# Gated delta-rule state loop: half-height (64-partition) matmuls replaced by full 128-partition matmuls with zero-padded operands

A Trainium2 kernel in Tile, reviewed for correctness before it was run.

## The reference

~~~python
import math
import jax, jax.numpy as jnp
from jax import lax
import numpy as np
D_MODEL = 2048
BATCH = 1
SEQ = 512
DEPTH = 1
N_DN_HEADS = 6
DN_HEAD_DIM = 128
DN_WIDTH = N_DN_HEADS * DN_HEAD_DIM
DN_QKV_WIDTH = 3 * DN_WIDTH
DN_CONV = 4
DN_CHUNK = 64
DT_MIN = 0.001
DT_MAX = 0.1
N_SWA_HEADS = 6
N_SWA_KV = 2
SWA_HEAD_DIM = 128
SWA_WIDTH = N_SWA_HEADS * SWA_HEAD_DIM
SWA_KV_WIDTH = N_SWA_KV * SWA_HEAD_DIM
WINDOW = 128
SWA_BLOCK = 128
MEM_LEN = 256
N_MEM_HEADS = 4
MEM_HEAD_DIM = 128
MEM_WIDTH = N_MEM_HEADS * MEM_HEAD_DIM
N_BUCKETS = 32
MAX_DISTANCE = 128
N_BRANCHES = 3
D_FF = 4 * D_MODEL
EPS = 1e-6
IN_SIZES = [DN_QKV_WIDTH, DN_WIDTH, N_DN_HEADS, N_DN_HEADS,
            SWA_WIDTH, SWA_KV_WIDTH, SWA_KV_WIDTH, MEM_WIDTH, N_BRANCHES * D_MODEL]
IN_WIDTH = sum(IN_SIZES)
IN_SPLITS = [int(v) for v in np.cumsum(IN_SIZES[:-1])]
kernel_name = "hybrid_gdn_swa_memxattn_layer"
def rms_norm(x, w, eps=EPS):
    xf = x.astype(jnp.float32)
    y = xf * lax.rsqrt(jnp.mean(xf * xf, axis=-1, keepdims=True) + eps)
    return (y * w.astype(jnp.float32)).astype(x.dtype)
def l2_norm(x, eps=EPS):
    xf = x.astype(jnp.float32)
    return xf * lax.rsqrt(jnp.sum(xf * xf, axis=-1, keepdims=True) + eps)
def causal_depthwise_conv(x, w):
    k = w.shape[0]
    return lax.conv_general_dilated(
        x, w[:, None, :].astype(x.dtype), window_strides=(1,), padding=[(k - 1, 0)],
        dimension_numbers=("NWC", "WIO", "NWC"), feature_group_count=x.shape[-1])
def t5_bucket(dist):
    n = jnp.maximum(dist, 0)
    max_exact = N_BUCKETS // 2
    nf = jnp.maximum(n, 1).astype(jnp.float32)
    large = max_exact + (jnp.log(nf / max_exact) / math.log(MAX_DISTANCE / max_exact)
                         * (N_BUCKETS - max_exact)).astype(jnp.int32)
    large = jnp.minimum(large, N_BUCKETS - 1)
    return jnp.where(n < max_exact, n, large)
def gated_delta_rule(q, k, v, beta, g):
    B, S, H, DK = q.shape
    DV = v.shape[-1]
    C = DN_CHUNK
    NC = S // C
    def chunks(t):
        return t.reshape(B, NC, C, H, -1).transpose(0, 3, 1, 2, 4)
    q, k, v = chunks(q), chunks(k), chunks(v)
    beta = beta.reshape(B, NC, C, H).transpose(0, 3, 1, 2)
    G = jnp.cumsum(g.reshape(B, NC, C, H).transpose(0, 3, 1, 2), axis=-1)
    idx = jnp.arange(C)
    strict = idx[:, None] > idx[None, :]
    incl = idx[:, None] >= idx[None, :]
    dG = G[..., :, None] - G[..., None, :]
    decay_strict = jnp.exp(jnp.where(strict, dG, -jnp.inf))
    decay_incl = jnp.exp(jnp.where(incl, dG, -jnp.inf))
    kk = jnp.einsum("bhnid,bhnjd->bhnij", k, k)
    a_mat = jnp.eye(C, dtype=jnp.float32) + beta[..., None] * kk * decay_strict
    rhs = jnp.concatenate([v * beta[..., None], k * (beta * jnp.exp(G))[..., None]], axis=-1)
    sol = lax.linalg.triangular_solve(a_mat, rhs, left_side=True, lower=True, unit_diagonal=True)
    u, w = sol[..., :DV], sol[..., DV:]
    p = jnp.einsum("bhnid,bhnjd->bhnij", q, k) * decay_incl
    qg = q * jnp.exp(G)[..., None]
    kd = k * jnp.exp(G[..., -1:] - G)[..., None]
    gc = jnp.exp(G[..., -1])
    xs = (jnp.moveaxis(u, 2, 0), jnp.moveaxis(w, 2, 0), jnp.moveaxis(p, 2, 0),
          jnp.moveaxis(qg, 2, 0), jnp.moveaxis(kd, 2, 0), jnp.moveaxis(gc, 2, 0))
    def step(state, inp):
        u_c, w_c, p_c, qg_c, kd_c, gc_c = inp
        delta = u_c - jnp.einsum("bhcd,bhdv->bhcv", w_c, state)
        o_c = jnp.einsum("bhcd,bhdv->bhcv", qg_c, state) + jnp.einsum("bhij,bhjv->bhiv", p_c, delta)
        state = gc_c[..., None, None] * state + jnp.einsum("bhcd,bhcv->bhdv", kd_c, delta)
        return state, o_c
    s0 = jnp.zeros((B, H, DK, DV), jnp.float32)
    _, o = lax.scan(step, s0, xs)
    return o.transpose(1, 0, 3, 2, 4).reshape(B, S, H, DV)
def sliding_window_attention(q, k, v, sinks, rel_bias):
    B, S, HQ, D = q.shape
    HKV = k.shape[2]
    G = HQ // HKV
    L = SWA_BLOCK
    NB = S // L
    qb = q.reshape(B, NB, L, HKV, G, D)
    def windows(t):
        tp = jnp.pad(t, ((0, 0), (L, 0), (0, 0), (0, 0))).reshape(B, NB + 1, L, HKV, D)
        return jnp.concatenate([tp[:, :-1], tp[:, 1:]], axis=2)
    kw, vw = windows(k), windows(v)
    logits = jnp.einsum("bnqhgd,bnkhd->bnhgqk", qb, kw).astype(jnp.float32) * (D ** -0.5)
    qi = jnp.arange(L)[:, None]
    kj = jnp.arange(2 * L)[None, :]
    dist = qi - kj + L
    bias = rel_bias[t5_bucket(dist)].astype(jnp.float32)
    bias = bias.transpose(2, 0, 1).reshape(HKV, G, L, 2 * L)
    key_pos = jnp.arange(NB)[:, None, None] * L + kj[None] - L
    valid = (dist >= 0) & (dist < WINDOW) & (key_pos >= 0)
    logits = jnp.where(valid[None, :, None, None], logits + bias, -jnp.inf)
    sink = jnp.broadcast_to(sinks.astype(jnp.float32).reshape(HKV, G, 1, 1), logits.shape[:-1] + (1,))
    probs = jax.nn.softmax(jnp.concatenate([logits, sink], axis=-1), axis=-1)[..., :-1]
    out = jnp.einsum("bnhgqk,bnkhd->bnqhgd", probs.astype(v.dtype), vw)
    return out.reshape(B, S, HQ * D)
def memory_cross_attention(q, k, v):
    B, S, H, D = q.shape
    logits = jnp.einsum("bshd,bmhd->bhsm", q, k).astype(jnp.float32) * (D ** -0.5)
    probs = jax.nn.softmax(logits, axis=-1)
    return jnp.einsum("bhsm,bmhd->bshd", probs.astype(v.dtype), v).reshape(B, S, H * D)
def setup_inputs(seed: int = 0) -> dict:
    key = jax.random.key(seed)
    ks = jax.random.split(key, 24)
    f32 = jnp.float32
    L = DEPTH
    def nrm(k, shape, scale):
        return jax.random.normal(k, shape, f32) * scale
    def gain(k, shape):
        return 1.0 + 0.02 * jax.random.normal(k, shape, f32)
    dt = jnp.exp(jax.random.uniform(ks[23], (L, N_DN_HEADS), f32, math.log(DT_MIN), math.log(DT_MAX)))
    return {
        "x": nrm(ks[0], (BATCH, SEQ, D_MODEL), 1.0),
        "mem": nrm(ks[1], (BATCH, MEM_LEN, D_MODEL), 1.0),
        "attn_norm_w": gain(ks[2], (L, D_MODEL)),
        "w_in": nrm(ks[3], (L, D_MODEL, IN_WIDTH), D_MODEL ** -0.5),
        "dn_conv_w": nrm(ks[4], (L, DN_CONV, DN_QKV_WIDTH), DN_CONV ** -0.5),
        "dn_A_log": jnp.log(jax.random.uniform(ks[5], (L, N_DN_HEADS), f32, 1.0, 16.0)),
        "dn_dt_bias": dt + jnp.log(-jnp.expm1(-dt)),
        "dn_out_norm_w": gain(ks[6], (L, DN_HEAD_DIM)),
        "swa_q_norm_w": gain(ks[7], (L, SWA_HEAD_DIM)),
        "swa_k_norm_w": gain(ks[8], (L, SWA_HEAD_DIM)),
        "swa_sinks": nrm(ks[9], (L, N_SWA_HEADS), 0.5),
        "rel_bias": nrm(ks[10], (N_BUCKETS, N_SWA_HEADS), 0.5),
        "mem_norm_w": gain(ks[11], (L, D_MODEL)),
        "w_mem_kv": nrm(ks[12], (L, D_MODEL, 2 * MEM_WIDTH), D_MODEL ** -0.5),
        "xq_norm_w": gain(ks[13], (L, MEM_HEAD_DIM)),
        "xk_norm_w": gain(ks[14], (L, MEM_HEAD_DIM)),
        "p_dn": nrm(ks[15], (L, DN_WIDTH, D_MODEL), DN_WIDTH ** -0.5),
        "p_swa": nrm(ks[16], (L, SWA_WIDTH, D_MODEL), SWA_WIDTH ** -0.5),
        "p_mem": nrm(ks[17], (L, MEM_WIDTH, D_MODEL), MEM_WIDTH ** -0.5),
        "w_out": nrm(ks[18], (L, D_MODEL, D_MODEL), D_MODEL ** -0.5),
        "mlp_norm_w": gain(ks[19], (L, D_MODEL)),
        "w_mlp_up": nrm(ks[20], (L, D_MODEL, D_FF), D_MODEL ** -0.5),
        "w_mlp_down": nrm(ks[21], (L, D_FF, D_MODEL), D_FF ** -0.5),
    }
def reference(x, mem, attn_norm_w, w_in, dn_conv_w, dn_A_log, dn_dt_bias, dn_out_norm_w,
              swa_q_norm_w, swa_k_norm_w, swa_sinks, rel_bias, mem_norm_w, w_mem_kv,
              xq_norm_w, xk_norm_w, p_dn, p_swa, p_mem, w_out, mlp_norm_w, w_mlp_up, w_mlp_down):
    B, S, _ = x.shape
    M = mem.shape[1]
    f32 = jnp.float32
    for l in range(DEPTH):
        h = rms_norm(x, attn_norm_w[l])
        proj = h @ w_in[l]
        dn_qkv, dn_z, dn_b, dn_a, sq, sk, sv, mq, gate_logits = jnp.split(proj, IN_SPLITS, axis=-1)
        qkv = jax.nn.silu(causal_depthwise_conv(dn_qkv, dn_conv_w[l]))
        q_dn, k_dn, v_dn = jnp.split(qkv, 3, axis=-1)
        q_dn = l2_norm(q_dn.reshape(B, S, N_DN_HEADS, DN_HEAD_DIM)) * (DN_HEAD_DIM ** -0.5)
        k_dn = l2_norm(k_dn.reshape(B, S, N_DN_HEADS, DN_HEAD_DIM))
        v_dn = v_dn.reshape(B, S, N_DN_HEADS, DN_HEAD_DIM).astype(f32)
        beta = jax.nn.sigmoid(dn_b.astype(f32))
        g = -jnp.exp(dn_A_log[l].astype(f32)) * jax.nn.softplus(dn_a.astype(f32) + dn_dt_bias[l].astype(f32))
        o_dn = gated_delta_rule(q_dn, k_dn, v_dn, beta, g)
        z = dn_z.reshape(B, S, N_DN_HEADS, DN_HEAD_DIM).astype(f32)
        o_dn = (rms_norm(o_dn, dn_out_norm_w[l]) * jax.nn.silu(z)).astype(x.dtype).reshape(B, S, DN_WIDTH)
        q_s = rms_norm(sq.reshape(B, S, N_SWA_HEADS, SWA_HEAD_DIM), swa_q_norm_w[l])
        k_s = rms_norm(sk.reshape(B, S, N_SWA_KV, SWA_HEAD_DIM), swa_k_norm_w[l])
        v_s = sv.reshape(B, S, N_SWA_KV, SWA_HEAD_DIM)
        o_swa = sliding_window_attention(q_s, k_s, v_s, swa_sinks[l], rel_bias)
        mkv = rms_norm(mem, mem_norm_w[l]) @ w_mem_kv[l]
        mk, mv = jnp.split(mkv, 2, axis=-1)
        q_m = rms_norm(mq.reshape(B, S, N_MEM_HEADS, MEM_HEAD_DIM), xq_norm_w[l])
        k_m = rms_norm(mk.reshape(B, M, N_MEM_HEADS, MEM_HEAD_DIM), xk_norm_w[l])
        v_m = mv.reshape(B, M, N_MEM_HEADS, MEM_HEAD_DIM)
        o_mem = memory_cross_attention(q_m, k_m, v_m)
        gates = jax.nn.sigmoid(gate_logits.astype(f32)).astype(x.dtype).reshape(B, S, N_BRANCHES, D_MODEL)
        merged = (gates[:, :, 0] * (o_dn @ p_dn[l])
                  + gates[:, :, 1] * (o_swa @ p_swa[l])
                  + gates[:, :, 2] * (o_mem @ p_mem[l]))
        x = x + merged @ w_out[l]
        h2 = rms_norm(x, mlp_norm_w[l])
        x = x + jnp.square(jax.nn.relu(h2 @ w_mlp_up[l])) @ w_mlp_down[l]
    return x
_first_inputs = setup_inputs
def setup_inputs(seed=0):
    import zlib
    import numpy as np
    out = dict(_first_inputs(seed))
    spreads = {}
    factors = {'attn_norm_w': 4.684,
     'dn_A_log': 2.955,
     'dn_out_norm_w': 8.0,
     'swa_q_norm_w': 8.0,
     'swa_k_norm_w': 8.0,
     'swa_sinks': 8.0,
     'mem_norm_w': 8.0,
     'xq_norm_w': 8.0,
     'xk_norm_w': 8.0,
     'mlp_norm_w': 3.331}
    for name, (base, spread) in spreads.items():
        noise = np.random.default_rng([zlib.crc32(name.encode()), seed]).standard_normal(out[name].shape)
        drawn = base * np.exp(spread * noise) if base else spread * noise
        out[name] = __import__('jax').numpy.asarray(drawn.astype(out[name].dtype))
    for name, factor in factors.items():
        out[name] = (out[name] * factor).astype(out[name].dtype)
    return out
_drawn_inputs = setup_inputs
def setup_inputs(seed=0):
    import zlib
    import numpy as np
    out = dict(_drawn_inputs(seed))
    spreads = {}
    factors = {'dn_out_norm_w': 2.693,
     'swa_sinks': 200.0,
     'rel_bias': 123.208,
     'mlp_norm_w': 4.031,
     'swa_q_norm_w': 16.534,
     'swa_k_norm_w': 18.635,
     'mem_norm_w': 2.916,
     'xq_norm_w': 2.691,
     'xk_norm_w': 2.927}
    for name, (base, spread) in spreads.items():
        noise = np.random.default_rng([zlib.crc32(name.encode()), seed]).standard_normal(out[name].shape)
        drawn = base * np.exp(spread * noise) if base else spread * noise
        out[name] = __import__('jax').numpy.asarray(drawn.astype(out[name].dtype))
    for name, factor in factors.items():
        out[name] = (out[name] * factor).astype(out[name].dtype)
    return out
~~~

## The kernel before

This version passed the check below.

Parts that the change does not touch are left out, as marked.

~~~python
from contextlib import ExitStack
import concourse.bass as bass
import concourse.tile as tile
from concourse import mybir
from concourse._compat import with_exitstack
F32 = mybir.dt.float32
F32R = mybir.dt.float32r
BF16 = mybir.dt.bfloat16
AF = mybir.ActivationFunctionType
ALU = mybir.AluOpType
AX = mybir.AxisListType
P = 128
D = 2048
S = 512
NT = S // P
KT = D // P
NH = 6
HD = 128
DFF = 8192
EPS = 1e-6
NEG = -1.0e30
COL_DN = 0
COL_BA = 3072
COL_SQ = 3084
COL_SK = 3852
COL_SV = 4108
COL_MQ = 4364
COL_G = 4876
SCALE = HD ** -0.5
N_SLOTS = 75
YA, YB, YC, YX, YM = 10, 9, 5, 4, 14
RAWS = 4
SEVEN = (
# ... lines 34 to 42 left out
def tile_layer(ctx: ExitStack, tc: tile.TileContext, a, out: bass.AP):
    nc = tc.nc
    const = ctx.enter_context(tc.tile_pool(name="const", bufs=1))
    st = ctx.enter_context(tc.tile_pool(name="st", bufs=1))
    big = ctx.enter_context(tc.tile_pool(name="big", bufs=1))
    wp = ctx.enter_context(tc.tile_pool(name="wp", bufs=1))
    dram = ctx.enter_context(tc.tile_pool(name="dram", bufs=1, space=bass.MemoryType.DRAM))
    pacc = ctx.enter_context(tc.tile_pool(name="pacc", bufs=4, space=bass.MemoryType.PSUM))
    psm = ctx.enter_context(tc.tile_pool(name="psm", bufs=4, space=bass.MemoryType.PSUM))
    def T(name, dt=F32, shape=(P, 512)):
        return big.tile(list(shape), dt, tag="T", bufs=N_SLOTS, name=name)
    def acc_tile(name):
        return pacc.tile([P, 512], F32, tag="acc", name=name)
    def sm(name, shape=(P, 512)):
        return psm.tile(list(shape), F32, tag="sm", name=name)
    def small(name, n, tag=None, bufs=2):
        return st.tile([P, n], F32, tag=tag or name, bufs=bufs, name=name)
    def junk(n):
        return st.tile([P, n], BF16, tag="jk", bufs=2, padded_shape=[P, 512], name="jk")
    ident = const.tile([P, P], F32, name="ident")
# ... lines 63 to 73 left out
    vmem = const.tile([P, 16], F32, name="vmem")
    nc.vector.tensor_copy(out=vmem, in_=vps[:, 0:16])
    mhalf = const.tile([P, 16], F32, name="mhalf")
# ... lines 77 to 79 left out
    def wload(src, n):
        raw = wp.tile([P, 2, n], F32, tag="raw", bufs=RAWS, padded_shape=[P, 2, 512], name="raw")
# ... lines 82 to 87 left out
    def wsplit(raw, n):
        hi = wp.tile([P, 2, n], F32R, tag="whi", bufs=3, padded_shape=[P, 2, 512], name="whi")
        nc.scalar.copy(out=hi, in_=raw)
        lo = wp.tile([P, 2, n], F32R, tag="wlo", bufs=3, padded_shape=[P, 2, 512], name="wlo")
        nc.vector.tensor_tensor(out=lo, in0=raw, in1=hi.bitcast(F32), op=ALU.subtract)
        return hi, lo
    def rows(w, k0, c0, n):
        return w[k0:k0 + 2 * P, c0:c0 + n].rearrange("(k p) c -> p k c", p=P)
    last_mm = [None]
    def mm3(ps, l_hi, l_lo, r_hi, r_lo, first, last):
# ... lines 98 to 100 left out
    def feat_major(srcs, act, nacc):
        accs = [acc_tile("fa") for _ in range(nacc)]
        ng_ = len(srcs)
        for g, s in enumerate(srcs):
            hi, lo = wload(s, nacc * P)
            for j in range(nacc):
                for k in range(2):
                    ah, al = act[2 * g + k]
                    c = slice(j * P, (j + 1) * P)
                    mm3(accs[j], hi[:, k, c], lo[:, k, c], ah, al, g == 0 and k == 0, g == ng_ - 1 and k == 1)
                pump()
        return accs
    def tok_major(srcs, act, n, ntok):
        accs = [acc_tile("ta") for _ in range(ntok)]
        ng_ = len(srcs)
        for g, s in enumerate(srcs):
            hi, lo = wload(s, n)
            for t in range(ntok):
                for k in range(2):
                    ah, al = act[2 * g + k]
                    c = slice(t * P, (t + 1) * P)
                    mm3(accs[t][:, :n], ah[:, c], al[:, c], hi[:, k, :], lo[:, k, :], g == 0 and k == 0, g == ng_ - 1 and k == 1)
                pump()
        return accs
    def split_evac(ps, w_ap, hi, lo):
        nc.scalar.activation(out=hi, in_=ps, func=AF.Copy, scale=w_ap)
# ... lines 127 to 134 left out
    def start(gen):
        bg.append(gen)
        return gen
    def finish(*gens):
        while any(g in bg for g in gens):
            pump()
    hm = []
    def mem_transposed(kp):
# ... lines 143 to 149 left out
        for k in range(2):
            kt = 2 * kp + k
            split_evac(ps[:, k, :], vmem[:, kt:kt + 1], hh[:, k, :], hl[:, k, :])
            hm.append((hh[:, k, :], hl[:, k, :]))
    w_kv = a["w_mem_kv"][0]
    def kv_chunk(c0, on_group):
        accs = [acc_tile("kv") for _ in range(2)]
        for g in range(8):
            on_group(g)
            hi, lo = wload(rows(w_kv, 256 * g, c0, 512), 512)
            for t in range(2):
                for k in range(2):
                    ah, al = hm[2 * g + k]
                    c = slice(t * P, (t + 1) * P)
                    mm3(accs[t], ah[:, c], al[:, c], hi[:, k, :], lo[:, k, :], g == 0 and k == 0, g == 7 and k == 1)
                pump()
        return accs
    x_p = [[T("xx") for _ in range(4)] for _ in range(4)]
    def first(g):
# ... lines 169 to 176 left out
    vcol = const.tile([P, P], F32, name="vcol")
    wk_swa = const.tile([P, 1], F32, name="wk_swa")
    wk_mem = const.tile([P, 1], F32, name="wk_mem")
    def late_constants():
        vrow = T("vrow", shape=(P, P))
        nc.gpsimd.memset(vrow, 0.0)
        nc.scalar.dma_start(out=vrow[0:16], in_=a["attn_norm_w"].rearrange("o (r c) -> (o r) c", c=P))
        nc.scalar.dma_start(out=vrow[32:48], in_=a["mlp_norm_w"].rearrange("o (r c) -> (o r) c", c=P))
# ... lines 185 to 193 left out
    cm = const.tile([P, 5, P], F32, name="cm")
    nc.scalar.dma_start(out=cm, in_=a["c_mat"][:, P:].rearrange("p (a b) -> p a b", a=5))
    anti, tri, strict, sel0, sel1 = [cm[:, i, :] for i in range(5)]
    cc = const.tile([P, 5, 64], F32, name="cc")
    nc.scalar.dma_start(out=cc, in_=a["c_blk"].rearrange("p (a b) -> p a b", a=5))
    tri_c, strict_c, lev4, lev5, low16 = [cc[:, i, :] for i in range(5)]
    cw = const.tile([P, 4], F32, name="cw")
    nc.scalar.dma_start(out=cw, in_=a["c_sel"])
    tri_r = const.tile([P, P], F32R, name="tri_r")
    strict_r = const.tile([P, P], F32R, name="strict_r")
    nc.vector.tensor_copy(out=tri_r, in_=tri)
    nc.vector.tensor_copy(out=strict_r, in_=strict)
    brow = const.tile([P, 3, NH], F32, name="brow")
    for i, n in enumerate(("dn_A_log", "dn_dt_bias", "swa_sinks")):
        nc.scalar.dma_start(out=brow[:, i, :], in_=a[n][0].partition_broadcast(P))
    eye16 = const.tile([32, 256], F32, name="eye16")
    nc.scalar.dma_start(out=eye16, in_=a["c_eye"])
    ones = const.tile([P, 2], F32, name="ones")
    nc.gpsimd.memset(ones, 1.0)
    hT = []
    def x_norm():
        pieces = []
        for t in range(4):
            row = []
            ss = small("ss_x", 4)
            for c in range(4):
                xt = x_p[t][c]
                nc.scalar.activation(out=junk(512), in_=xt, func=AF.Square, accum_out=ss[:, c:c + 1])
                row.append(xt)
                if c % 2:
                    yield
# ... lines 225 to 229 left out
            for c in range(4):
                nc.vector.tensor_scalar(out=row[c], in0=row[c], scalar1=ri, scalar2=None, op0=ALU.mult)
            pieces.append(row)
            yield
        for _ in range(YX):
            yield
        for kt in range(KT):
# ... lines 237 to 241 left out
            split_evac(ps.rearrange("p t c -> p (t c)"), vcol[:, kt:kt + 1], hh, hl)
            hT.append((hh, hl))
            if kt % 2:
                yield
    kmT = [T("kmT", shape=(P, 2, 256)) for _ in range(2)]
    rmem = const.tile([P, 2], F32, name="rmem")
    def mem_post():
# ... lines 249 to 259 left out
        for t in range(2):
# ... lines 261 to 268 left out
            nc.vector.tensor_tensor(out=m4, in0=m4, in1=rk.unsqueeze(2).broadcast_to([P, 4, P]), op=ALU.mult)
            mkn.append(m4)
            yield
        for _ in range(4):
# ... lines 273 to 281 left out
    for t in range(2):
        m = T("mk_sb")
        nc.scalar.copy(out=m, in_=mk[t])
        mk_sb.append(m)
    xn = start(x_norm())
    mp_ = start(mem_post())
    mvp = kv_chunk(512, lambda g: pump(1))
    mv = []
    for t in range(2):
        m = T("mv")
        nc.scalar.activation(out=m, in_=mvp[t], func=AF.Copy, scale=rmem[:, t:t + 1])
        mv.append(m)
    finish(xn)
    toep = []
    def rel_tiles():
# ... lines 297 to 300 left out
        rel = T("rel", shape=(P, P))
        nc.gpsimd.memset(rel, 0.0)
        nc.scalar.dma_start(out=rel[:32, :NH], in_=a["rel_bias"])
        yield
        bps = sm("bps", (P, 384))
        nc.tensor.matmul(bps, lhsT=rel, rhs=oh, start=True, stop=True)
        ev = T("ev", shape=(P, 384))
        nc.vector.tensor_tensor(out=ev, in0=bps, in1=ng, op=ALU.add)
        scr = dram.tile([NH, 384], F32, name="scr")
# ... lines 310 to 312 left out
        for hp in range(NH // 2):
            rv = T("rv", shape=(P, 2, 256))
            for j in range(2):
                base = scr[2 * hp + j, :]
                nc.scalar.dma_start(out=rv[:, j, :], in_=bass.AP(tensor=base.tensor, offset=base.offset, ap=[[1, P], [1, 256]]))
            rvs.append(rv)
        yield
        for hp in range(NH // 2):
            tps = sm("tps", (P, 2, 256))
            for j in range(2):
                nc.tensor.matmul(tps[:, j, :], lhsT=anti, rhs=rvs[hp][:, j, :], start=True, stop=True)
            tt = T("toep", shape=(P, 2, 256))
            nc.vector.tensor_copy(out=tt, in_=tps)
# ... lines 326 to 329 left out
    for g in range(8):
        raw = wp.tile([P, 2, 268], F32, tag="raw", bufs=RAWS, padded_shape=[P, 2, 512], name="raw")
# ... lines 332 to 334 left out
        for t in range(4):
            for k in range(2):
                ah, al = hT[2 * g + k]
                c = slice(t * P, (t + 1) * P)
                mm3(accs[t][:, :268], ah[:, c], al[:, c], hi[:, k, :], lo[:, k, :], g == 0 and k == 0, g == 7 and k == 1)
        pump()
    bak = []
    for t in range(4):
        b_ = T("bak_sb", shape=(P, 268))
        nc.scalar.copy(out=b_, in_=accs[t][:, :268])
        bak.append(b_)
    beta = const.tile([P, 4, NH], F32, name="beta")
    gg = const.tile([P, 4, NH], F32, name="gg")
    eg = const.tile([P, 4, 4, NH], F32, name="eg")
    gr_ = const.tile([P, 4, NH], F32R, name="gr")
    gr = gr_.bitcast(F32)
    gl = const.tile([P, 4, NH], F32, name="gl")
    expG, expL, gc = eg[:, 0], eg[:, 1], (eg[:, 2], eg[:, 3])
    kT = [T("kT") for _ in range(2)]
    def th_(name):
        return small(name, 24, bufs=1).rearrange("p (t h) -> p t h", t=4)
    def decay():
        bb, xa, na = th_("bb"), th_("xa"), th_("na")
# ... lines 358 to 388 left out
        for i, m in enumerate((tri, strict, sel0, sel1)):
            nc.tensor.matmul(gps[:, i, :], lhsT=m, rhs=gflat, start=True, stop=True)
        nc.scalar.activation(out=eg, in_=gps.rearrange("p i (t h) -> p i t h", h=NH), func=AF.Exp)
        yield
    def win_keys():
        kns = []
        for t in range(4):
# ... lines 396 to 402 left out
            nc.vector.tensor_tensor(out=kn, in0=kn, in1=rk.unsqueeze(2).broadcast_to([P, 2, P]), op=ALU.mult)
            kns.append(kn)
            yield
        yield
# ... lines 407 to 417 left out
    for t in range(4):
        if t % 2 == 0:
            v = T("vS", shape=(P, 2, 256))
        nc.scalar.copy(out=v[:, t % 2, :], in_=v4[t][:, :256])
        vS.append(v[:, t % 2, :])
    oT = {}
    def bc(x):
        return x.unsqueeze(2).broadcast_to([P, 4, P])
    def bc64(x):
        return x.unsqueeze(2).broadcast_to([P, 4, 64])
    def bm64(m):
        return m.unsqueeze(1).broadcast_to([P, 4, 64])
    def q_stats(qt):
        sq = T("sq")
        nc.scalar.activation(out=sq, in_=qt, func=AF.Square)
        sp = sm("sp", (P, 4))
        for t in range(4):
            nc.tensor.matmul(sp[:, t:t + 1], lhsT=sq[:, t * P:(t + 1) * P], rhs=ones[:, 0:1], start=True, stop=True)
        ms = small("q_ms", 4, bufs=3)
        nc.vector.tensor_scalar(out=ms, in0=sp, scalar1=1.0 / HD, scalar2=EPS, op0=ALU.mult, op1=ALU.add)
        rq = small("q_r", 4, bufs=3)
        rsqrt(rq, ms, 4)
        nc.vector.tensor_scalar(out=rq, in0=rq, scalar1=SCALE, scalar2=None, op0=ALU.mult)
        return rq
    def swa_head(h, qt):
        g = h // 3
# ... lines 444 to 446 left out
        for b in range(2):
            lp = sm("lp", (P, 2, 256))
            lg = T("lg", shape=(P, 2, 256))
            for j in range(2):
                n = 2 * b + j
                qs = qt[:, n * P:(n + 1) * P]
                if n == 0:
                    nc.tensor.matmul(lp[:, j, P:], lhsT=qs, rhs=kT[g][:, 0:P], start=True, stop=True)
                    nc.gpsimd.memset(lg[:, j, 0:P], NEG)
                    nc.vector.scalar_tensor_tensor(out=lg[:, j, P:], in0=lp[:, j, P:], scalar=rq[:, n:n + 1], in1=toep[h][:, P:], op0=ALU.mult, op1=ALU.add)
                else:
                    nc.tensor.matmul(lp[:, j, :], lhsT=qs, rhs=kT[g][:, (n - 1) * P:(n + 1) * P], start=True, stop=True)
                    nc.vector.scalar_tensor_tensor(out=lg[:, j, :], in0=lp[:, j, :], scalar=rq[:, n:n + 1], in1=toep[h], op0=ALU.mult, op1=ALU.add)
            mx = small("mx", 2, bufs=4)
# ... lines 461 to 474 left out
            ptS = T("ptS", shape=(P, 4, P))
            i0 = 1 if b == 0 else 0
            for i in range(i0, 4):
                nc.tensor.transpose(pt[:, i, :], lg[:, i // 2, (i % 2) * P:(i % 2 + 1) * P], ident)
            nc.scalar.copy(out=ptS[:, i0:, :], in_=pt[:, i0:, :])
            yield
            ops = sm("o_ps", (P, 256))
            for j in range(2):
                n = 2 * b + j
                oc = ops[:, j * P:(j + 1) * P]
                if n > 0:
                    nc.tensor.matmul(oc, lhsT=vS[n - 1][:, g * P:(g + 1) * P], rhs=ptS[:, 2 * j, :], start=True, stop=False)
                nc.tensor.matmul(oc, lhsT=vS[n][:, g * P:(g + 1) * P], rhs=ptS[:, 2 * j + 1, :], start=(n == 0), stop=True)
            if o is None:
                o = T("oT")
            nc.scalar.copy(out=o[:, b * 256:(b + 1) * 256], in_=ops)
            yield
        oT["s", h] = o
    def mem_head(h, qt):
        rq = q_stats(qt)
        yield
        o = None
        for b in range(2):
            lp = sm("lp", (P, 2, 256))
            for j in range(2):
                t = 2 * b + j
                nc.tensor.matmul(lp[:, j, :], lhsT=qt[:, t * P:(t + 1) * P], rhs=kmT[h // 2][:, h % 2, :], start=True, stop=True)
            mx = small("mx", 2, bufs=4)
            nc.vector.tensor_reduce(out=mx, in_=lp, axis=AX.X, op=ALU.max)
            nc.vector.scalar_tensor_tensor(out=mx, in0=mx, scalar=-1.0, in1=rq[:, 2 * b:2 * b + 2], op0=ALU.mult, op1=ALU.mult)
            sums = small("sums", 2, bufs=4)
            lg = T("lg", shape=(P, 2, 256))
            for j in range(2):
                t = 2 * b + j
                nc.scalar.activation(out=lg[:, j, :], in_=lp[:, j, :], func=AF.Exp, scale=rq[:, t:t + 1], bias=mx[:, j:j + 1], accum_out=sums[:, j:j + 1])
            nc.vector.reciprocal(out=sums, in_=sums)
            nc.vector.tensor_tensor(out=lg, in0=lg, in1=sums.unsqueeze(2).broadcast_to([P, 2, 256]), op=ALU.mult)
            yield
            yield
            yield
            pt = sm("pt", (P, 4, P))
            ptS = T("ptS", shape=(P, 4, P))
            for i in range(4):
                nc.tensor.transpose(pt[:, i, :], lg[:, i // 2, (i % 2) * P:(i % 2 + 1) * P], ident)
            nc.scalar.copy(out=ptS, in_=pt)
            yield
            ops = sm("o_ps", (P, 256))
            for j in range(2):
                for m in range(2):
                    nc.tensor.matmul(ops[:, j * P:(j + 1) * P], lhsT=mv[m][:, h * P:(h + 1) * P], rhs=ptS[:, 2 * j + m, :], start=(m == 0), stop=(m == 1))
            if o is None:
                o = T("oT")
            nc.scalar.copy(out=o[:, b * 256:(b + 1) * 256], in_=ops)
            yield
        oT["m", h] = o
    def queries(c0, heads, need):
        accs = feat_major([rows(w_in, 256 * g, c0, len(heads) * P) for g in range(8)], hT, len(heads))
        finish(*need)
        for j, nm in enumerate(heads):
            qt = T("qt")
            nc.scalar.copy(out=qt, in_=accs[j])
            start((swa_head if nm[0] == "s" else mem_head)(int(nm[1]), qt))
    queries(COL_MQ, ("m0", "m1", "m2", "m3"), (mp_,))
    def dn_head(h, raws, z, zg):
        cv = []
        def t4(x):
            return x.rearrange("p (t c) -> p t c", t=4)
        nc.vector.tensor_tensor(out=z, in0=z, in1=zg, op=ALU.mult)
        WQ = [T("WQ", shape=(P, 2, 256)) for _ in range(2)]
        qv = [w_.rearrange("p t (a c) -> p t a c", a=4)[:, :, ::3, :] for w_ in WQ]
        kv_ = [w_.rearrange("p t (a c) -> p t a c", a=4)[:, :, 1:3, :] for w_ in WQ]
        def r4(y, i):
            return y[:, i * 256:(i + 1) * 256].rearrange("p (t a c) -> p t a c", t=2, a=2)
        for j in range(3):
            ti = j * NH + h
            w = [vcol[:, 48 + 18 * k + ti:49 + 18 * k + ti] for k in range(4)]
            raw = raws[j]
            c = T("conv")
            cv.append(c)
            nc.vector.tensor_scalar(out=c, in0=raw, scalar1=w[3], scalar2=None, op0=ALU.mult)
            for k in (2, 1, 0):
                d = 3 - k
                nc.vector.scalar_tensor_tensor(out=c[:, d:], in0=raw[:, :S - d], scalar=w[k], in1=c[:, d:], op0=ALU.mult, op1=ALU.add)
            nc.scalar.activation(out=raw, in_=c, func=AF.Sigmoid)
            if j == 2:
                nc.vector.tensor_tensor(out=c, in0=c, in1=raw, op=ALU.mult)
            else:
                for i in range(2):
                    nc.vector.tensor_tensor(out=(qv, kv_)[j][i], in0=r4(c, i), in1=r4(raw, i), op=ALU.mult)
            yield
        v = cv[2]
        def kt_(t, c=None):
            b0 = 64 if c is None else 64 + 64 * c
            return WQ[t // 2][:, t % 2, b0:b0 + (P if c is None else 64)]
        gt = T("gt", F32R, (P, 2, 4, 64))
        gs = T("gs", F32R, (P, 2, 4, 64))
        for i, part in enumerate((gr, gl)):
            nc.gpsimd.tensor_tensor(out=gt[:, i], in0=bm64(tri_c), in1=bc64(part[:, :, h]), op=ALU.mult)
            nc.gpsimd.tensor_tensor(out=gs[:, i], in0=bm64(strict_c), in1=bc64(part[:, :, h]), op=ALU.mult)
        sq = raws[0]
        for i in range(2):
            nc.scalar.activation(out=r4(sq, i), in_=qv[i], func=AF.Square)
        kp = sm("kp", (P, 4, P))
        for t in range(4):
            nc.tensor.transpose(kp[:, t, :], kt_(t), ident)
        ss = small("dn_ss", 8)
        for t in range(4):
            nc.scalar.activation(out=junk(P), in_=kp[:, t, :], func=AF.Square, accum_out=ss[:, 4 + t:5 + t])
        kd = T("kd", shape=(P, 4, P))
        nc.vector.tensor_tensor(out=kd, in0=kp, in1=bc(expL[:, :, h]), op=ALU.mult)
        vp = sm("vp", (P, 4, P))
        for t in range(4):
            nc.tensor.transpose(vp[:, t, :], v[:, t * P:(t + 1) * P], ident)
        V2 = T("V2", shape=(P, 4, P))
        nc.scalar.copy(out=V2, in_=vp)
        yield
        sp = sm("sp", (P, 4))
        for t in range(4):
            nc.tensor.matmul(sp[:, t:t + 1], lhsT=sq[:, t * P:(t + 1) * P], rhs=ones[:, 0:1], start=True, stop=True)
        nc.vector.tensor_copy(out=ss[:, 0:4], in_=sp)
        nc.vector.tensor_scalar(out=ss, in0=ss, scalar1=EPS, scalar2=None, op0=ALU.add)
# ... lines 596 to 602 left out
        nc.vector.tensor_tensor(out=r2b, in0=rb, in1=r[:, 4:8], op=ALU.mult)
        nr2bg = small("dn_nr2bg", 4, bufs=3)
        nc.vector.scalar_tensor_tensor(out=nr2bg, in0=r2b, scalar=-1.0, in1=expG[:, :, h], op0=ALU.mult, op1=ALU.mult)
        yield
        dp = sm("dp", (P, 2, 256))
# ... lines 608 to 611 left out
        E = raws[1].rearrange("p (a t c) -> p a t c", a=2, t=4)
        nc.scalar.activation(out=E, in_=dp.rearrange("p a (t c) -> p a t c", t=4), func=AF.Exp)
        EL, EP = E[:, 0], E[:, 1]
        nc.gpsimd.tensor_tensor(out=EL, in0=EL, in1=bc64(r2b), op=ALU.mult)
        nc.gpsimd.tensor_tensor(out=EP, in0=EP, in1=bm64(tri_c), op=ALU.mult)
        nc.vector.tensor_tensor(out=V2, in0=V2, in1=bc(rb), op=ALU.mult)
        yield
        kk = sm("kk", (P, 2, 4, 64))
        for t in range(4):
            for c in range(2):
                rs = slice(64 * c, 64 * c + 64)
                ks = kt_(t, c)
                nc.tensor.matmul(kk[rs, 0, t, :], lhsT=ks, rhs=ks, start=True, stop=True)
                nc.tensor.matmul(kk[rs, 1, t, :], lhsT=ks, rhs=qv[t // 2][:, t % 2, c, :], start=True, stop=True)
        LL = cv[0].rearrange("p (a t c) -> p a t c", a=2, t=4)
        L = LL[:, 0]
# ... lines 628 to 632 left out
        sc = dram.tile([4, P, 16], F32, tag="sc1", bufs=2, name="sc1")
# ... lines 634 to 636 left out
        PT = EP
        nc.vector.tensor_tensor(out=PT, in0=kk[:, 1], in1=EP, op=ALU.mult)
        for _ in range(YB):
            yield
        X = zg[0:32, 256:512]
# ... lines 642 to 644 left out
        for j in range(15):
            n, m = 15 - j, j + 1
            tmp = st.tile([32, 64], F32, tag="xt", bufs=2, name="xt")
            t3 = tmp[:, :n * m].rearrange("p (r c) -> p r c", c=m)
            nc.vector.tensor_tensor(out=t3, in0=L3[:, j + 1:, j:j + 1].broadcast_to([32, n, m]), in1=X3[:, j:j + 1, 0:m].broadcast_to([32, n, m]), op=ALU.mult)
            nc.vector.tensor_tensor(out=X3[:, j + 1:, 0:m], in0=X3[:, j + 1:, 0:m], in1=t3, op=ALU.subtract)
            if j in (2, 5, 8, 11):
                yield
        sc = dram.tile([32, 256], F32, tag="sc2", bufs=2, name="sc2")
        nc.scalar.dma_start(out=sc, in_=X)
        tcm = small("dn_tc", 64)
        nc.scalar.dma_start(out=tcm.rearrange("p (t c) -> p t c", t=4), in_=sc.rearrange("(t b) (r c) -> (b r) t c", t=4, r=16))
        for _ in range(YA):
            yield
        TR = cv[1].rearrange("p (a t c) -> p a t c", a=2, t=4)
        Tm, R = TR[:, 0], TR[:, 1]
        nc.gpsimd.tensor_tensor(
            out=Tm.rearrange("p t (b c) -> p t b c", b=4),
            in0=tcm.rearrange("p (t c) -> p t c", t=4).unsqueeze(2).broadcast_to([P, 4, 4, 16]),
            in1=cw.unsqueeze(1).unsqueeze(3).broadcast_to([P, 4, 4, 16]),
            op=ALU.mult,
        )
        Lm4, Lm5 = ml, LL[:, 1]
        nc.gpsimd.tensor_tensor(out=Lm4, in0=L, in1=bm64(lev4), op=ALU.mult)
        nc.gpsimd.tensor_tensor(out=Lm5, in0=L, in1=bm64(lev5), op=ALU.mult)
        yield
        yield
        def bmm(ps, lt, rh):
            for t in range(4):
                for c in range(2):
                    rs = slice(64 * c, 64 * c + 64)
                    nc.tensor.matmul(ps[rs, t, :], lhsT=lt[rs, t, :], rhs=rh(rs, t), start=True, stop=True)
        up = sm("up", (P, 4, 64))
        bmm(up, Tm, lambda rs, t: ident[rs, rs])
        nc.scalar.copy(out=R, in_=up)
        yield
        yield
        for l, Lm in ((4, Lm4), (5, Lm5)):
            xps = sm("xps", (P, 4, 64))
            bmm(xps, Lm, lambda rs, t: R[rs, t, :])
            Xm = Lm
            nc.scalar.copy(out=Xm, in_=xps)
            yield
            yy = sm("yy", (P, 2, 4, 64))
            bmm(yy[:, 0], Tm, lambda rs, t: Xm[rs, t, :])
            if l == 4:
                bmm(yy[:, 1], Xm, lambda rs, t: Tm[rs, t, :])
                nc.vector.tensor_tensor(out=R, in0=R, in1=yy[:, 0], op=ALU.subtract)
                nc.vector.tensor_tensor(out=Tm, in0=Tm, in1=yy[:, 1], op=ALU.subtract)
            else:
                nc.vector.tensor_tensor(out=R, in0=R, in1=yy[:, 0], op=ALU.subtract)
            yield
        yield
        o_tok = t4(v)
        so = small("dn_so", 4, bufs=3)
        Sst = None
        for t in range(4):
            for c in range(2):
                rs = slice(64 * c, 64 * c + 64)
                ro = slice(64 - 64 * c, 128 - 64 * c)
                if Sst is None:
                    tmp = V2[rs, t, :]
                else:
                    ps1 = sm("ps1", (P, P))
                    nc.tensor.matmul(ps1, lhsT=WQ[t // 2][:, t % 2, 128 * c:128 * c + 128], rhs=Sst, start=True, stop=True)
                    tmp = V2[rs, t, :]
                    nc.vector.scalar_tensor_tensor(out=tmp, in0=ps1[ro, :], scalar=nr2bg[rs, t:t + 1], in1=tmp, op0=ALU.mult, op1=ALU.add)
                    nc.scalar.activation(out=o_tok[rs, t, :], in_=ps1[rs, :], func=AF.Copy, scale=expG[rs, t, h:h + 1])
                    yield
                dps = sm("dps", (P, P))
                nc.tensor.matmul(dps[rs, :], lhsT=R[rs, t, :], rhs=tmp, start=True, stop=True)
                dt_ = st.tile([P, P], F32, tag="delta", bufs=3, name="delta")
                delta = dt_[rs, :]
                nc.scalar.copy(out=delta, in_=dps[rs, :])
                yield
                if not (t == 3 and c == 1):
                    ps2 = sm("ps2", (P, P))
                    nc.tensor.matmul(ps2, lhsT=kd[rs, t, :], rhs=delta, start=True, stop=True)
                    Sn = st.tile([P, P], F32, tag="state", bufs=4, name="state")
                    if Sst is None:
                        nc.vector.tensor_copy(out=Sn, in_=ps2)
                    else:
                        nc.vector.scalar_tensor_tensor(out=Sn, in0=Sst, scalar=gc[c][:, t, h:h + 1], in1=ps2, op0=ALU.mult, op1=ALU.add)
                    Sst = Sn
                ps3 = sm("ps3", (P, P))
                nc.tensor.matmul(ps3[rs, :], lhsT=PT[rs, t, :], rhs=delta, start=True, stop=True)
                if t == 0 and c == 0:
                    nc.scalar.copy(out=o_tok[rs, t, :], in_=ps3[rs, :])
                else:
                    nc.vector.tensor_tensor(out=o_tok[rs, t, :], in0=o_tok[rs, t, :], in1=ps3[rs, :], op=ALU.add)
                yield
            nc.scalar.activation(out=junk(P), in_=o_tok[:, t, :], func=AF.Square, accum_out=so[:, t:t + 1])
        f2 = small("dn_f2", 4)
        nc.vector.tensor_tensor(out=f2, in0=fq, in1=fq, op=ALU.mult)
        nc.vector.tensor_tensor(out=f2, in0=f2, in1=so, op=ALU.mult)
        nc.vector.tensor_scalar(out=f2, in0=f2, scalar1=1.0 / HD, scalar2=EPS, op0=ALU.mult, op1=ALU.add)
        ro_ = small("dn_ro", 4)
        rsqrt(ro_, f2, 4)
        nc.vector.tensor_tensor(out=ro_, in0=ro_, in1=fq, op=ALU.mult)
        nc.vector.tensor_tensor(out=o_tok, in0=o_tok, in1=bc(ro_), op=ALU.mult)
        for _ in range(YC):
            yield
        ofp = sm("ofp", (P, 4, P))
        for t in range(4):
            nc.tensor.transpose(ofp[:, t, :], o_tok[:, t, :], ident)
        nc.vector.scalar_tensor_tensor(out=z, in0=ofp.rearrange("p t c -> p (t c)"), scalar=vcol[:, 120:121], in1=z, op0=ALU.mult, op1=ALU.mult)
        oT["d", h] = z
    for h in range(NH):
        src = [w_in[256 * g:256 * (g + 1), 0:3072].rearrange("(k p) (a b) -> p k a b", p=P, b=768)[:, :, :, h * P:(h + 1) * P] for g in range(8)]
        accs = feat_major(src, hT, 4)
        finish(dc_)
        raws = []
        for j in range(3):
            raw = T("craw")
            nc.scalar.copy(out=raw, in_=accs[j])
            raws.append(raw)
        zg = T("zg")
        nc.scalar.activation(out=zg, in_=accs[3], func=AF.Sigmoid)
        z = T("oT")
        nc.scalar.copy(out=z, in_=accs[3])
        start(dn_head(h, raws, z, zg))
    queries(COL_SQ, ("s0", "s1", "s2", "s3"), (rt_, wk_))
    queries(COL_SQ + 512, ("s4", "s5"), ())
    merged = [None] * KT
    mT = [None] * KT
    for bi, (br, nk, pw, gi) in enumerate((("m", 4, a["p_mem"][0], 2), ("s", 6, a["p_swa"][0], 1), ("d", 6, a["p_dn"][0], 0))):
        while bg and any((br, k) not in oT for k in range(nk)):
            pump(3)
        ob = []
        for k in range(nk):
            hh = T("ob_h", F32R)
            hl = T("ob_l", F32R)
            nc.scalar.copy(out=hh, in_=oT[br, k])
            nc.vector.tensor_tensor(out=hl, in0=oT[br, k], in1=hh.bitcast(F32), op=ALU.subtract)
            ob.append((hh, hl))
        for jg in range(4):
            accs = feat_major([rows(w_in, 256 * g, COL_G + gi * D + jg * 512, 512) for g in range(8)], hT, 4)
            sg = []
            for j in range(4):
                s_ = T("sg")
                nc.scalar.activation(out=s_, in_=accs[j], func=AF.Sigmoid)
                sg.append(s_)
            accs = feat_major([rows(pw, 256 * g, jg * 512, 512) for g in range(nk // 2)], ob, 4)
            for j in range(4):
# ... lines 789 to 794 left out
                nc.vector.tensor_tensor(out=sg[j], in0=accs[j], in1=sg[j], op=ALU.mult)
                nc.gpsimd.tensor_tensor(out=merged[kt], in0=merged[kt], in1=sg[j], op=ALU.add)
                if bi == 2:
                    hh = T("m_h", F32R)
                    hl = T("m_l", F32R)
                    nc.scalar.copy(out=hh, in_=merged[kt])
                    nc.vector.tensor_tensor(out=hl, in0=merged[kt], in1=hh.bitcast(F32), op=ALU.subtract)
                    mT[kt] = (hh, hl)
    w_out = a["w_out"][0]
    x1 = {}
    ssx = const.tile([P, 4, 4], F32, name="ssx")
    h2 = []
    for c in range(4):
# ... lines 808 to 815 left out
        for k in range(4):
# ... lines 817 to 822 left out
            split_evac(ps.rearrange("p t c -> p (t c)"), vcol[:, 32 + kt:33 + kt], hh, hl)
            h2.append((hh, hl))
    r2 = const.tile([P, 4], F32, name="r2")
    nc.vector.tensor_reduce(out=r2, in_=ssx, axis=AX.X, op=ALU.add)
# ... lines 827 to 830 left out
    NE = 8
    nr2 = const.tile([P, 4], F32, name="nr2")
    nc.vector.tensor_scalar(out=nr2, in0=r2, scalar1=-1.0, scalar2=None, op0=ALU.mult)
    sgn = {1: (ALU.add, r2), -1: (ALU.subtract, nr2)}
    def up_steps(e_, u):
        for half in range(2):
            accs = [acc_tile("fa") for _ in range(4)]
            for g in range(8):
                hi, lo = wload(rows(w_up, 256 * g, e_ * 1024 + half * 512, 512), 512)
                for j in range(4):
                    for k in range(2):
                        ah, al = h2[2 * g + k]
                        c = slice(j * P, (j + 1) * P)
                        mm3(accs[j], hi[:, k, c], lo[:, k, c], ah, al, g == 0 and k == 0, g == 7 and k == 1)
                if g < 7:
# ... lines 846 to 855 left out
    def split(src):
        hh = T("a_h", F32R, (P, 2, 256))
        hl = T("a_l", F32R, (P, 2, 256))
        nc.scalar.copy(out=hh, in_=src)
        nc.vector.tensor_tensor(out=hl, in0=src, in1=hh.bitcast(F32), op=ALU.subtract)
        return hh, hl
    def down_units(e_, u):
        for at, bt, ct in SEVEN:
            act = []
            for i in range(2):
                t0, k0, _ = at[0]
                src = u[2 * k0 + i, t0]
                if len(at) == 2:
                    t1, k1, s1 = at[1]
                    both = T("a_s", shape=(P, 2, 256))
                    nc.vector.tensor_tensor(out=both, in0=src, in1=u[2 * k1 + i, t1], op=sgn[s1][0])
                    src = both
                act.append(split(src))
            for c in range(2):
                accs = [sm("da") for _ in range(2)]
                for i in range(2):
                    raws = []
                    for k0, m0, _ in bt:
                        raw = wp.tile([P, 2, 512], F32, tag="raw", bufs=RAWS, name="raw")
                        nc.sync.dma_start(out=raw, in_=rows(w_dn, e_ * 1024 + k0 * 512 + i * 256, m0 * 1024 + c * 512, 512))
                        raws.append(raw)
                    if len(bt) == 2:
                        nc.vector.tensor_tensor(out=raws[0], in0=raws[0], in1=raws[1], op=sgn[bt[1][2]][0])
                    hi, lo = wsplit(raws[0], 512)
                    ah, al = act[i]
                    for t in range(2):
                        for k in range(2):
                            cs = slice(t * P, (t + 1) * P)
                            mm3(accs[t], ah[:, k, cs], al[:, k, cs], hi[:, k, :], lo[:, k, :], i == 0 and k == 0, i == 1 and k == 1)
                for t in range(2):
# ... lines 891 to 909 left out
    for c in range(4):
        accs = [sm("da") for _ in range(4)]
        for g in range(4):
            hi, lo = wload(rows(w_dn, e_ * 1024 + 256 * g, c * 512, 512), 512)
            for t in range(4):
                for k in range(2):
                    ah, al = us[g, t // 2]
                    cs = slice((t % 2) * P, (t % 2 + 1) * P)
                    mm3(accs[t], ah[:, k, cs], al[:, k, cs], hi[:, k, :], lo[:, k, :], g == 0 and k == 0, g == 3 and k == 1)
        for t in range(4):
            nc.vector.scalar_tensor_tensor(out=x1[t, c], in0=accs[t], scalar=r2[:, t:t + 1], in1=x1[t, c], op0=ALU.mult, op1=ALU.add)
            nc.sync.dma_start(out=out[0, t * P:(t + 1) * P, c * 512:(c + 1) * 512], in_=x1[t, c])
def _constants():
# ... lines 923 to 938 left out
    def level(b):
        return (r // (2 * b) == c // (2 * b)) & (r % (2 * b) >= b) & (c % (2 * b) < b)
    c_blk = np.concatenate([r <= c, r > c, level(16), level(32), (r // 16 == c // 16) & (r > c)], axis=1)
    c_sel = r // 16 == np.arange(4)[None, :]
# ... lines 943 to 952 left out
    out = {"c_mat": c_mat, "c_blk": c_blk, "c_sel": c_sel, "c_eye": c_eye, "c_hot": c_hot, "c_neg": c_neg}
    return {n_: np.ascontiguousarray(v, dtype=np.float32) for n_, v in out.items()}
_INS = [
    "x", "mem", "attn_norm_w", "w_in", "dn_conv_w", "dn_A_log", "dn_dt_bias", "dn_out_norm_w",
# ... lines 957 to 959 left out
def kernel(**inputs):
# ... lines 961 to 967 left out
    for n, v in data.items():
        arrays[f"in_{n}_dram"] = v
        aps[n] = nc.dram_tensor(f"in_{n}_dram", v.shape, mybir.dt.from_np(v.dtype), kind="ExternalInput").ap()
    o = nc.dram_tensor("out_0_dram", (1, S, D), F32, kind="ExternalOutput").ap()
    with tile.TileContext(nc) as tc:
        tile_layer(tc, aps, o)
    r = _run(nc, [arrays], core_ids=[0])
    return r.results[0]["out_0_dram"]
~~~

## The change

The sequential state loop of each delta-net head ran its small products on 64 partitions. The change makes the delta, state-update and intra-chunk output matmuls use the whole 128x128 array. Each chunk's right-hand side and delta are placed in persistent scratch tiles whose other 64 partitions are zeroed once. The stationary operand is then a 128-column window over two neighbouring blocks, and only the useful half of the PSUM result is read. Two rotating pairs of scratch tiles per chunk parity let consecutive steps overlap.

~~~diff
--- before.py
+++ after.py
@@ -534,8 +534,17 @@
             qt = T("qt")
             nc.scalar.copy(out=qt, in_=accs[j])
             start((swa_head if nm[0] == "s" else mem_head)(int(nm[1]), qt))
     queries(COL_MQ, ("m0", "m1", "m2", "m3"), (mp_,))
+    pads = []
+    for c in range(2):
+        pair = []
+        for i in range(4):
+            pd_ = const.tile([P, P], F32, name="pad")
+            nc.gpsimd.memset(pd_[64 - 64 * c:128 - 64 * c, :], 0.0)
+            pair.append(pd_)
+        pads.append(pair)
+    turn = [0, 0]
     def dn_head(h, raws, z, zg):
         cv = []
         def t4(x):
             return x.rearrange("p (t c) -> p t c", t=4)
@@ -697,42 +706,46 @@
         yield
         o_tok = t4(v)
         so = small("dn_so", 4, bufs=3)
         Sst = None
+        def window(flat, t, c):
+            b0, at = (t - 1, 1) if c or t == 3 else (t, 0)
+            return flat[:, 256 + 64 * b0:384 + 64 * b0], slice(64 * at, 64 * at + 64)
         for t in range(4):
             for c in range(2):
                 rs = slice(64 * c, 64 * c + 64)
                 ro = slice(64 - 64 * c, 128 - 64 * c)
+                tmp, delta = [pads[c][2 * (turn[c] % 2) + i] for i in range(2)]
+                turn[c] += 1
                 if Sst is None:
-                    tmp = V2[rs, t, :]
+                    nc.vector.tensor_copy(out=tmp[rs, :], in_=V2[rs, t, :])
                 else:
                     ps1 = sm("ps1", (P, P))
                     nc.tensor.matmul(ps1, lhsT=WQ[t // 2][:, t % 2, 128 * c:128 * c + 128], rhs=Sst, start=True, stop=True)
-                    tmp = V2[rs, t, :]
-                    nc.vector.scalar_tensor_tensor(out=tmp, in0=ps1[ro, :], scalar=nr2bg[rs, t:t + 1], in1=tmp, op0=ALU.mult, op1=ALU.add)
+                    nc.vector.scalar_tensor_tensor(out=tmp[rs, :], in0=ps1[ro, :], scalar=nr2bg[rs, t:t + 1], in1=V2[rs, t, :], op0=ALU.mult, op1=ALU.add)
                     nc.scalar.activation(out=o_tok[rs, t, :], in_=ps1[rs, :], func=AF.Copy, scale=expG[rs, t, h:h + 1])
                     yield
                 dps = sm("dps", (P, P))
-                nc.tensor.matmul(dps[rs, :], lhsT=R[rs, t, :], rhs=tmp, start=True, stop=True)
-                dt_ = st.tile([P, P], F32, tag="delta", bufs=3, name="delta")
-                delta = dt_[rs, :]
-                nc.scalar.copy(out=delta, in_=dps[rs, :])
+                lt, at = window(cv[1], t, c)
+                nc.tensor.matmul(dps, lhsT=lt, rhs=tmp, start=True, stop=True)
+                nc.scalar.copy(out=delta[rs, :], in_=dps[at, :])
                 yield
                 if not (t == 3 and c == 1):
                     ps2 = sm("ps2", (P, P))
-                    nc.tensor.matmul(ps2, lhsT=kd[rs, t, :], rhs=delta, start=True, stop=True)
+                    nc.tensor.matmul(ps2, lhsT=kd[:, t, :], rhs=delta, start=True, stop=True)
                     Sn = st.tile([P, P], F32, tag="state", bufs=4, name="state")
                     if Sst is None:
                         nc.vector.tensor_copy(out=Sn, in_=ps2)
                     else:
                         nc.vector.scalar_tensor_tensor(out=Sn, in0=Sst, scalar=gc[c][:, t, h:h + 1], in1=ps2, op0=ALU.mult, op1=ALU.add)
                     Sst = Sn
                 ps3 = sm("ps3", (P, P))
-                nc.tensor.matmul(ps3[rs, :], lhsT=PT[rs, t, :], rhs=delta, start=True, stop=True)
+                lt, at = window(raws[1], t, c)
+                nc.tensor.matmul(ps3, lhsT=lt, rhs=delta, start=True, stop=True)
                 if t == 0 and c == 0:
-                    nc.scalar.copy(out=o_tok[rs, t, :], in_=ps3[rs, :])
+                    nc.scalar.copy(out=o_tok[rs, t, :], in_=ps3[at, :])
                 else:
-                    nc.vector.tensor_tensor(out=o_tok[rs, t, :], in0=o_tok[rs, t, :], in1=ps3[rs, :], op=ALU.add)
+                    nc.vector.tensor_tensor(out=o_tok[rs, t, :], in0=o_tok[rs, t, :], in1=ps3[at, :], op=ALU.add)
                 yield
             nc.scalar.activation(out=junk(P), in_=o_tok[:, t, :], func=AF.Square, accum_out=so[:, t:t + 1])
         f2 = small("dn_f2", 4)
         nc.vector.tensor_tensor(out=f2, in0=fq, in1=fq, op=ALU.mult)
~~~

## The check

The check is the build for the chip, then a run in the instruction-level simulator with its race detector on. The run must end, and the outputs must be finite and agree with the reference within bounds. The ways it can end:

A. it passes
B. a data race: two accesses to the same memory (SBUF, PSUM or DRAM) that nothing orders, a PSUM bank conflict among them
C. a semaphore race: a wait that different increments can meet, or an increment or clear that is not ordered with a wait and can change what the wait sees
D. deadlock or hang: instructions wait on each other for ever, whether the build finds the cycle, the simulator stops, or the run times out
E. NaN or inf turns up in an output or on the way
F. wrong values: finite, but they differ from the reference by more than the check allows
G. a read of memory that was never written or still holds another tile's data, or an access out of bounds
H. the build refuses the kernel: no space, an operand or instruction that the hardware rules do not allow, or a check of the builder such as low-precision accumulation
I. the chip stops the program with an error

## The review, before the run

**Slots of the new scratch tiles (least trusted).** Eight tiles are made in a double loop by `pd_ = const.tile([P, P], F32, name="pad")`. The pool is `tc.tile_pool(name="const", bufs=1)`, and the call gives neither `tag` nor `bufs`. A tile without `tag=` or `offset=` takes its tag from its name, so tiles made in a loop share that tag's slots. All eight therefore share one slot.

Every other `const.tile` call shown has its own name. Tiles meant to coexist elsewhere carry an explicit count, such as `tag="T", bufs=N_SLOTS` or the removed `tag="delta", bufs=3`.

All eight must be live together:
- The memset of `pads[0][0]` takes the slot.
- The memset of `pads[0][1]` is that tile's first write, so it must wait until `pads[0][0]` is released. That happens only after every access to it.
- `pads[0][0]` is `tmp` for c=0 whenever `turn[0]` is even. There are 6 heads × 4 = 24 such trips, so it is used on 12 of them.
- In the first head it is used at t=0 and again at t=2.
- The t=2 use needs `Sst`, which comes from `rhs=delta` at t=0. That delta is `pads[0][1]`, which has no slot yet.

So `pads[0][1]` waits for the release of `pads[0][0]`, and `pads[0][0]` waits for work that uses `pads[0][1]`. Even the first trip uses `tmp` and `delta` together. Reordering other ready work cannot break this cycle, and the scheduler finds it at build time. Distinct names, or `bufs=8`, would remove it.

**Window indices: safe.** R occupies columns 256–511 of `cv[1]`, and PT occupies the same columns of `raws[1]`.
- c=0, t=0..2 starts at 256, 320 and 384 and uses output half 0.
- c=0, t=3 starts at 384 and uses half 1.
- c=1, t=0 starts at 192 and uses half 1.
- c=1, t=1..3 starts at 256, 320 and 384 and uses half 1.

No window passes column 512, and the chosen half is block t each time.

**Extra columns and rows: safe.** The window at 192 takes in Tm block 3 or the last EL block. Tm is written in full by the gpsimd product, and EL is written by the `Exp` activation. Their products land in PSUM rows that are never read. R, PT and `kd` are written on all 128 partitions, so the other half meets only finite values times zero.

**Zero halves: safe given real slots.** The memset covers `64 - 64 * c:128 - 64 * c`, while `tmp` and `delta` are written only on `rs`. A tile always serves the same c, so its zeros survive.

**Partition shifts: safe.** Reading `dps[at, :]` into `delta[rs, :]` shifts by 64 partitions for c=0, t=3. The passing version already shifted `ps1[ro, :]` into `rs`. Each vector operation has at most one PSUM tensor input.

**PSUM: safe.** `dps`, `ps2` and `ps3` are each single start/stop matmuls of 128 fp32 columns in their own `sm` tiles. Semaphores and bank ordering come from Tile.

**Reuse across heads: some doubt.** `turn` is shared by interleaved generators. Three heads in the state loop at once could overwrite a pair that an earlier head has yet to read. A head issues 8 × 4 = 32 pumps during projection, while its state loop yields 2 + 7 × 3 = 23 times. If a pump advances each generator once, state loops barely overlap, and two pairs cover two heads. This would matter only after the slot problem.

**Space: tight but secondary.** The 75 T slots take 150 KiB and `wp` takes 40 KiB of about 208 KiB. Eight separate pads would add 4 KiB and dropping `delta` saves 1.5 KiB. With a shared tag only 0.5 KiB is added.

**Numerics: safe.** The padding adds exact zeros in fp32.

Chances: A 8%, B 1%, C 1%, D 79%, E 1%, F 3%, G 3%, H 3%, I 1%.

Forecast: D.

## The result

The version deadlocked.

~~~text
DeadlockException: Deadlock detected!
Tile pad_1750 (needed by I-1751, InstMemset from kernel.py::543) is waiting for a slot of tag 'pad' (without tag= or offset=, a tile's tag is its name) of pool 'const' (bufs=1); all of that tag's slots are held by pad_1748.
Tile fa_3925 (needed by I-3936, InstMatmult from kernel.py::98) is waiting for a slot of tag 'acc' of pool 'pacc' (bufs=4); all of that tag's slots are held by fa_3315, fa_3316, fa_3317, fa_3318.
Tile whi_4220 (needed by I-4221, InstTensorCopy from kernel.py::90) is waiting for a slot of tag 'whi' (without tag= or offset=, a tile's tag is its name) of pool 'wp' (bufs=3); all of that tag's slots are held by whi_3932, whi_4065, whi_4169.
Tile raw_4468 (needed by I-4469, InstDMACopy from kernel.py::86) is waiting for a slot of tag 'raw' (without tag= or offset=, a tile's tag is its name) of pool 'wp' (bufs=4); all of that tag's slots are held by raw_4217, raw_4275, raw_4369, raw_4420.
If the tiles on a line above must be live at the same time, raise bufs= for their tag or give some of them another tag.
  line 985, in kernel: with tile.TileContext(nc) as tc:
~~~

## The repair

A later version passed the same check. Against the failing version:

~~~diff
--- before.py
+++ after.py
@@ -530,26 +530,23 @@
     def queries(c0, heads, need):
         accs = feat_major([rows(w_in, 256 * g, c0, len(heads) * P) for g in range(8)], hT, len(heads))
         finish(*need)
         for j, nm in enumerate(heads):
             qt = T("qt")
             nc.scalar.copy(out=qt, in_=accs[j])
             start((swa_head if nm[0] == "s" else mem_head)(int(nm[1]), qt))
     queries(COL_MQ, ("m0", "m1", "m2", "m3"), (mp_,))
     pads = []
-    for c in range(2):
-        pair = []
-        for i in range(4):
-            pd_ = const.tile([P, P], F32, name="pad")
-            nc.gpsimd.memset(pd_[64 - 64 * c:128 - 64 * c, :], 0.0)
-            pair.append(pd_)
-        pads.append(pair)
-    turn = [0, 0]
+    for i in range(3):
+        pd_ = T("pad", shape=(P, 4, P))
+        nc.gpsimd.memset(pd_[64:128, 0:2, :], 0.0)
+        nc.gpsimd.memset(pd_[0:64, 2:4, :], 0.0)
+        pads.append(pd_)
     def dn_head(h, raws, z, zg):
         cv = []
         def t4(x):
             return x.rearrange("p (t c) -> p t c", t=4)
         nc.vector.tensor_tensor(out=z, in0=z, in1=zg, op=ALU.mult)
         WQ = [T("WQ", shape=(P, 2, 256)) for _ in range(2)]
         qv = [w_.rearrange("p t (a c) -> p t a c", a=4)[:, :, ::3, :] for w_ in WQ]
         kv_ = [w_.rearrange("p t (a c) -> p t a c", a=4)[:, :, 1:3, :] for w_ in WQ]
         def r4(y, i):
@@ -708,20 +705,19 @@
         so = small("dn_so", 4, bufs=3)
         Sst = None
         def window(flat, t, c):
             b0, at = (t - 1, 1) if c or t == 3 else (t, 0)
             return flat[:, 256 + 64 * b0:384 + 64 * b0], slice(64 * at, 64 * at + 64)
         for t in range(4):
             for c in range(2):
                 rs = slice(64 * c, 64 * c + 64)
                 ro = slice(64 - 64 * c, 128 - 64 * c)
-                tmp, delta = [pads[c][2 * (turn[c] % 2) + i] for i in range(2)]
-                turn[c] += 1
+                tmp, delta = [pads[h % 3][:, 2 * c + i, :] for i in range(2)]
                 if Sst is None:
                     nc.vector.tensor_copy(out=tmp[rs, :], in_=V2[rs, t, :])
                 else:
                     ps1 = sm("ps1", (P, P))
                     nc.tensor.matmul(ps1, lhsT=WQ[t // 2][:, t % 2, 128 * c:128 * c + 128], rhs=Sst, start=True, stop=True)
                     nc.vector.scalar_tensor_tensor(out=tmp[rs, :], in0=ps1[ro, :], scalar=nr2bg[rs, t:t + 1], in1=V2[rs, t, :], op0=ALU.mult, op1=ALU.add)
                     nc.scalar.activation(out=o_tok[rs, t, :], in_=ps1[rs, :], func=AF.Copy, scale=expG[rs, t, h:h + 1])
                     yield
                 dps = sm("dps", (P, P))
~~~

## Why

**Fault.** The cause is one line inside a double loop: `pd_ = const.tile([P, P], F32, name="pad")`. The call gives no `tag=` and no `bufs=`. The tool states the rule: "without tag= or offset=, a tile's tag is its name". The pool is declared `tc.tile_pool(name="const", bufs=1)`. Two trips over `c` and four over `i` make eight tiles, all of tag `pad`, and that tag has one slot.

**Code order.** The memset of `pads[0][0]` comes first, and the memset of `pads[0][1]` comes one trip later. Every other use of either tile comes later still, inside `dn_head`. The first memset takes the slot. The second is its own tile's first write and needs the same slot.

The message fits. Line 543 is the memset, `pad_1748` is the holder and `pad_1750` the waiter. One tile number and one instruction number per trip would make them neighbours. `pads[0][0]` cannot be released early, so the holder is the first pad and the waiter the second.

**Cycle.** `pads[0][0]` stays live until the last even turn of c=0. There are 6 × 4 = 24 such trips, and 12 of them are even. Only six of the 24 have t=0, so at least six even trips have t>0.

A trip with t>0 writes `tmp` from `ps1`, and `ps1` needs `Sst`. `Sst` goes back to the head's first `ps2`, which reads `rhs=delta`. That delta is `pads[0][1]` or `pads[0][3]`. Both stand behind the holder for the one slot. The holder therefore waits for work that needs the waiter or a tile queued behind the waiter, however the heads interleave.

**The other three lines.** These look like back-up.
- `fa_3925` has no accumulator, so its matmul cannot run.
- The `whi` tiles then stay held, and after them the `raw` tiles.

The log does not print why `fa_3315` to `fa_3318` are not evacuated. A reading that fits the code starts from a delta that is never written, so `ps2` is never written. Later `sm` tiles then wait behind it, since tiles of a tag are first written in code order. Later `T` tiles such as a later head's `kd` wait in turn, and with them the evacuations into `T` tiles. This link is inferred.

**Repair.** `pd_ = T("pad", shape=(P, 4, P))` removes the fault. `T` passes `tag="T", bufs=N_SLOTS`, which is 75 slots, so the three tiles can be live together. Each tile carries four 128-column blocks, a `tmp` and a `delta` for each `c`. The new memsets clear rows 64–127 of blocks 0–1 and rows 0–63 of blocks 2–3, the same idle halves as before. The lookup `pads[h % 3][:, 2 * c + i, :]` follows from that layout. This is a cure: tiles that must coexist no longer share one slot, and the later version passed.

Replacing `turn` with `h % 3` is not needed to break this cycle. It gives each head its own tile until head h+3. Whether the shared `turn` would have let interleaved heads overwrite each other is not settled, because the failing version stopped first.

The `window` helper, the full-height matmuls and the `at` reads are unchanged in the version that passed. They did not have to change for the deadlock to go.

`bufs=8` on the pad call, or eight distinct names, would break this cycle, space aside; it would leave the question of the shared `turn` open. Space would grow from 0.5 to 4 KiB per partition. Not run.

## On a chip

The exception is raised while the kernel is built, on the `with tile.TileContext(nc) as tc:` line, so no program reached a chip that could do harm. It concerns slot assignment in the build, not chip behaviour, and this rests on the tool message alone.

## The review in hindsight

The review was right. The deciding step was reading `const.tile([P, P], F32, name="pad")` against `bufs=1` and concluding that "All eight therefore share one slot". It then showed that the holder's later use depends on the waiter.

Two sentences are weaker than the argument needs. "In the first head it is used at t=0 and again at t=2" assumes that no other head advances `turn[0]` in between, although the review itself notes that `turn` is shared by interleaved generators. Counting 12 even trips against six trips with t=0 closes the cycle without that assumption.

"Even the first trip uses `tmp` and `delta` together" does not make a cycle by itself. On that trip the copy into `tmp` and the `dps` matmul can finish before `delta` is needed. Only a later use of the same `tmp` tile holds the slot.

The review's cures, distinct names or `bufs=8`, would remove the cycle, space aside, but were not run. The later version used the 75-slot tag.

## What to carry to other kernels

When a tile is created in a loop and the tiles are kept in a list, find its tag and that tag's `bufs`, and compare with how many must be live at once. In an SBUF or PSUM pool with `bufs=1`, tiles made under one name without their own `tag=`, `offset=` or `bufs=` take turns in one slot, so they cannot be live together. In a deadlock message, look first for a waiter and a holder of one tag with `bufs=1`; the other lines may only be work backed up behind them.
